# A change to a kernel

A Trainium2 kernel in raw Bass. Each change is traced through the code before it is run; then its result is given, and at the end why.

## The inputs

From the reference program:

~~~python
D_MODEL = 1024
BATCH = 1
SEQ = 1024
DEPTH = 1
CTX_LEN = 256
GRID_W = 64
D_MIX = D_MODEL
D_GMLP = D_MIX // 2
G_A = 4
GA_DIM = D_GMLP // G_A
CHUNK_A = 2 * GRID_W
D_MLSTM = D_MIX - D_GMLP
H_B = 4
HV = D_MLSTM // H_B
HK = HV // 2
D_QK = H_B * HK
CONV_W = 3
CHUNK_B = 128
N_GATES = 4 * H_B
D_IN = 2 * D_GMLP + 2 * D_QK + 2 * D_MLSTM + N_GATES
D_FF = 4 * D_MODEL
ALPHA = (2 * DEPTH) ** 0.25
BETA = (8 * DEPTH) ** -0.25
LN_EPS = 1e-5
_first_inputs = first_inputs
_narrow_inputs = first_inputs
DEPTH_2 = 2
HEAD_DIM = 64
ROT_DIM = HEAD_DIM // 4
ROPE_THETA = 500000.0
BLOCK = 128
NORM_EPS = 1e-6
RWKV_HEADS = 6
RWKV_WIDTH = RWKV_HEADS * HEAD_DIM
DECAY_RANK = 64
ICL_RANK = 64
GN_EPS = 64e-5
DECAY_SCALE = math.exp(-0.5)
DSA_HEADS = 4
DSA_WIDTH = DSA_HEADS * HEAD_DIM
IDX_HEADS = 8
IDX_DIM = 32
IDX_ROT_DIM = IDX_DIM // 4
DSA_TOPK = 256
DIL_WINDOWS = (128, 512, 2048)
DIL_RATES = (1, 4, 16)
DIL_GROUPS = 3
DIL_HEADS_PER_GROUP = 2
PLE_DIM = 256
def setup_inputs(seed=0):
    out = dict(first_inputs(seed))
    for name, value in second_inputs(seed + 1).items():
        if name != "x":
            out[name + "_2"] = value
    return out
def setup_inputs(seed=0):
    import zlib
    import numpy as np
    out = dict(_drawn_inputs(seed))
    spreads = {}
    factors = {'norm_g_2': 8.0,
     'rwkv_w_up_2': 200.0,
     'rwkv_a0_2': 8.0,
     'rwkv_a_up_2': 4.734,
     'rwkv_k_k_2': 200.0,
     'rwkv_k_a_2': 8.0,
     'rwkv_r_k_2': 5.496,
     'rwkv_ln_g_2': 200.0,
     'rwkv_ln_b_2': 200.0,
     'ple_norm_g_2': 200.0,
     'p_2': 57.995,
     'rwkv_w0_2': 39.774,
     'ple_w_gate_2': 64.0,
     'ple_w_proj_2': 58.278}
    for name, (base, spread) in spreads.items():
        noise = np.random.default_rng([zlib.crc32(name.encode()), seed]).standard_normal(out[name].shape)
        drawn = base * np.exp(spread * noise) if base else spread * noise
        out[name] = __import__('jax').numpy.asarray(drawn.astype(out[name].dtype))
    for name, factor in factors.items():
        out[name] = (out[name] * factor).astype(out[name].dtype)
    return out
~~~

## The kernel

This version passes the check below. Parts that the changes do not touch are left out, as marked.

~~~python
from collections import Counter
from contextlib import ExitStack
import math
import numpy as np
from itertools import chain, islice
import concourse.bass as bass
from concourse import mybir
F32 = mybir.dt.float32
U8 = mybir.dt.uint8
BF16 = mybir.dt.bfloat16
ALU = mybir.AluOpType
ACT = mybir.ActivationFunctionType
X = mybir.AxisListType.X
P = 128
D = 1024
KC = D // P
SEQ = 1024
# ... lines 18 to 21 left out
COL = 512
# ... lines 23 to 33 left out
START = 0
# ... lines 35 to 51 left out
    def sb(self, name, shape, dt=F32):
        return self.stack.enter_context(self.nc.sbuf_tensor(f"{self.name}_{name}", shape, dt))
# ... lines 54 to 101 left out
def front(nc, A, hT, hC, W):
    NA, NCH, G = NT + NTC, 4, 4
    HK = KC // 2
    with Phase(nc, "front") as ph:
        ident = ph.sb("ident", [P, P])
# ... lines 107 to 114 left out
        acc = ph.ps("acc", [P, 2, COL])
# ... lines 116 to 118 left out
        (cond_in, const_in, bias_in, padded, cond_silu, step, ada_made, part_out, cols_made, mod_ready, var_ready, sd_ready, normed, turned, placed) = (
            ph.sem(n) for n in names.split())
# ... lines 121 to 129 left out
        with ph.block() as block:
            @block.sync
            def _(sp):
# ... lines 133 to 139 left out
                sp.dma_start(ident[:, :], A["ident"]).then_inc(const_in, DMA)
# ... lines 141 to 160 left out
            def _(dve):
# ... lines 162 to 182 left out
                def part_copy(c):
                    dve.wait_ge(ada_made, START + c + 1)
                    dve.tensor_copy(part[:, c, :], acc[:, c % 2, :]).then_inc(part_out, 1)
# ... lines 186 to 272 left out
def mlstm_in(nc, A, S, hT, hC, WO):
# ... lines 274 to 288 left out
    with Phase(nc, "zin") as ph:
        wt, w_in = WO["wt"], WO["w_in"]
        ident, ones = ph.sb("ident", [P, P]), ph.sb("ones", [P, P])
        upto, fromon = ph.sb("upto", [P, P]), ph.sb("fromon", [P, P])
# ... lines 293 to 303 left out
        acc = ph.ps("acc", [P, 2, COL])
# ... lines 305 to 324 left out
        with ph.block() as block:
            @block.sync
            def _(sp):
                def keep(j):
                    n = TILES[j]
                    if j >= NTC:
# ... lines 331 to 333 left out
                        sp.dma_start(S["qT"][n], qkT[:, 0:2, off(n):off(n) + P]).then_inc(num_kept[j % 2], DMA)
# ... lines 335 to 352 left out
                for r, (c, n) in enumerate(ROUNDS):
                    if r in FIRST[1:5]:
                        sp.wait_ge(made, START + r)
# ... lines 356 to 387 left out
            def _(pe):
                hs = lambda n, k: hC[:, k, n * P:(n + 1) * P] if n < NTC else hT[:, k, (n - NTC) * P:(n - NTC + 1) * P]
                def round_(r):
# ... lines 391 to 404 left out
                    mm.then_inc(made, 1)
# ... lines 406 to 440 left out
                def second(j):
# ... lines 442 to 454 left out
                    mm.then_inc(scores, 1)
# ... lines 456 to 490 left out
            def _(act):
                def take(r):
# ... lines 493 to 496 left out
                    act.wait_ge(made, START + r + 1)
# ... lines 498 to 524 left out
                def exps(j):
                    i = lat_before(j)
                    act.wait_ge(gmask, START + i + 1)
                    act.wait_ge(num_made, START + i)
                    if i == 0:
                        for b in range(2):
                            act.wait_ge(row_kept[b], START + N_ADA // 2 * DMA)
                    for m in range(NJ):
                        ins = act.activation(wT[:, m, :], am[:, m, :], ACT.Exp, scale=-1.0, bias=a[:, TILES[j], m:m + 1])
                    ins.then_inc(wexp, 1)
# ... lines 535 to 568 left out
            def _(dve):
# ... lines 570 to 593 left out
                def spread(j):
# ... lines 595 to 597 left out
                    dve.tensor_tensor(diag[:, :, :], bc_mid(ident[:, :], NJ), bc_last(a[:, TILES[j], :], P), ALU.mult).then_inc(diag_a, 1)
                def maxima(j):
                    n = TILES[j]
                    dve.wait_ge(arow, START + j + 1)
                    if j >= NTC:
# ... lines 603 to 606 left out
                        dve.tensor_tensor(diag[:, :, :], bc_mid(ident[:, :], NJ), bc_last(sc[:, n, 1, :], P), ALU.mult).then_inc(diag_g, 1)
# ... lines 608 to 611 left out
                def masked(j):
# ... lines 613 to 616 left out
                def weigh(j):
                    i = lat_before(j)
                    dve.wait_ge(scores, START + i + 1)
# ... lines 620 to 689 left out
    return {"ident": ph.sb("ident", [P, P]), "wsT": ph.sb("wsT", [P, G_A, P]), "bs": ph.sb("bs", [P, G_A]), "rows": ph.sb("rows", [P, 3, 512]),
            "big": ph.sb("big", [P, 2, D]), "scale": ph.sb("scale", [P, KC]), "shift": ph.sb("shift", [P, KC]),
            "H": ph.sb("H", [P, NT, 2, H_B * HV]), "const_in": ph.sem("const_in")}
def mlstm_chain(nc, A, S, M, hT):
    NJ, NS_, FIRST_OWN = 2 * H_B, NT + 1, 3
    row = lambda q: S["mod"][0, q * D:(q + 1) * D]
    with Phase(nc, "chain") as ph:
# ... lines 697 to 699 left out
        qT = ph.sb("qT", [P, NT, 2, P])
# ... lines 701 to 712 left out
        with ph.block() as block:
            @block.sync
            def _(sp):
# ... lines 716 to 718 left out
                sp.dma_start(qT[:, :, :, :].rearrange("p n a t -> p n (a t)"), S["qT"][NTC:].rearrange("n p a t -> p n (a t)")).then_inc(qT_in, DMA)
# ... lines 720 to 829 left out
def mid(nc, A, S, ph, W, M, hT, Z):
    row = lambda q: S["mod"][0, q * D:(q + 1) * D]
    NG = G_A
    ident, wsT, bs, rows, big, scale, shift, H, const_in = (M[n] for n in "ident wsT bs rows big scale shift H const_in".split())
    w_out, w_ready = W["out"], W["ready"]
    uv, o = ph.sb("uv", [P, 3, 2, 512]), ph.sb("o", [P, 2, 512])
    st, mv, sd, nb = ph.sb("st", [P, 2, 5, 6]), ph.sb("mv", [P, 2, 5, 2]), ph.sb("sd", [P, 2, 5]), ph.sb("nb", [P, 2, 5])
# ... lines 837 to 847 left out
        ph.sem(n) for n in names)
    names = "turned taken_a taken_v wo_made summed var1 sd1 nb1 scaled1 x1_ready var2 sd2r nbr2 xn_ready".split()
    turned, taken_a, taken_v, wo_made, summed, var1, sd1, nb1, scaled1, x1_ready, var2, sd2r, nbr2, xn_ready = (ph.sem(n) for n in names)
# ... lines 851 to 860 left out
    with ph.block() as block:
# ... lines 862 to 915 left out
        def _(dve):
# ... lines 917 to 936 left out
            def slopes(n):
# ... lines 938 to 940 left out
                dve.scalar_tensor_tensor(nb[:, j, :], mv[:, j, :, 0], -1.0, sd[:, j, :], ALU.mult, ALU.mult).then_inc(nb0, 1)
# ... lines 942 to 1027 left out
        def _(act):
# ... lines 1029 to 1034 left out
            def groups(n):
# ... lines 1036 to 1039 left out
                act.activation(vn[:, j, :], uv[:, n % 3, 1, :], ACT.Identity, scale=sd[:, j, 4:5], bias=nb[:, j, 4:5]).then_inc(vn_scaled, 1)
# ... lines 1041 to 1087 left out
        def _(pe):
# ... lines 1089 to 1095 left out
            def turn(kind, n):
                k = turn_index(kind, n)
                pe.wait_ge(y_ready if kind == 1 else xn_ready, START + n + 1)
                if k >= 1:
                    pe.wait_ge(taken_a, START + k)
                    pe.wait_ge(taken_v, START + k)
                src = y if kind == 1 else xn
                for q in range(KC):
                    mm = pe.transpose(tr[:, q // 4, group(q % 4)], src[:, n % 2, group(q)], ident[:, :])
                mm.then_inc(turned, 1)
# ... lines 1106 to 1129 left out
def mlp(nc, A, S, hT, Z):
# ... lines 1131 to 1146 left out
    with Phase(nc, "mlp") as ph:
# ... lines 1148 to 1157 left out
        st, mv, sd, nb = ph.sb("st", [P, 2, 2, 6]), ph.sb("mv", [P, 2, 2]), ph.sb("sd", [P, 2]), ph.sb("nb", [P, 2])
        ss = ph.sb("ss", [P, NT])
        ident = ph.sb("ident", [P, P])
# ... lines 1161 to 1165 left out
        b_ready, xg_ready, gated, t_ready, var1, sd1, nb1, centered, x2_ready, sq, var2, sd2, rs2, xn_ready, turned, taken_a, taken_v = (ph.sem(n) for n in names)
# ... lines 1167 to 1187 left out
        with ph.block() as block:
            @block.sync
            def _(sp):
# ... lines 1191 to 1208 left out
                sp.dma_start(ident[:, :], A["ident"]).then_inc(const_in, DMA)
# ... lines 1210 to 1238 left out
            def _(dve):
# ... lines 1240 to 1338 left out
                def residual(n):
# ... lines 1340 to 1357 left out
                    dve.scalar_tensor_tensor(nb[:, j:j + 1], mv[:, j, 0:1], -1.0, sd[:, j:j + 1], ALU.mult, ALU.mult).then_inc(nb1, 1)
# ... lines 1359 to 1421 left out
            def _(act):
# ... lines 1423 to 1459 left out
                def recenter(n):
                    j = n % 2
                    act.wait_ge(nb1, START + n + 1)
                    act.activation(t[:, j, :], t[:, j, :], ACT.Identity, scale=sd[:, j:j + 1], bias=nb[:, j:j + 1]).then_inc(centered, 1)
# ... lines 1464 to 1519 left out
            def _(pe):
# ... lines 1521 to 1604 left out
                def turn(n, h, bank):
                    pe.wait_ge(xn_ready, START + n + 1)
                    if 2 * n + h >= 1:
                        pe.wait_ge(taken_a, START + (2 * n + h if n < 6 else n + 6))
                    if n == 7:
                        pe.wait_ge(taken_v, START + 1)
                    if n >= 6:
                        pe.wait_ge(pair_summed, START + 28)
                    for q in range(4):
                        mm = pe.transpose(bk[:, bank, group(q)], xn[:, group(4 * h + q)], ident[:, :])
                    mm.then_inc(turned, 1)
# ... lines 1616 to 1626 left out
def first_block(nc, A, S, hT, Z):
    with Phase(nc, "mid") as ph:
# ... lines 1629 to 1635 left out
        M = mid_buffers(ph)
# ... lines 1637 to 1660 left out
HD = 64
# ... lines 1662 to 1671 left out
DSA_H = 4
IDX_H, IDX_D = 8, 32
TOPK = 256
# ... lines 1675 to 1700 left out
class Opening:
# ... lines 1702 to 1704 left out
        self.L, self.V, self.low, self.high = L, V, low, high
        self.zc, self.kk = rwkv_buffers(hT)
        self.spare = rwkv_spare(L["spare"])
    def tensor(self, pe):
# ... lines 1709 to 1712 left out
        pe.transpose(self.low[:, 0:P], self.zc[:, 0, 4 * RW:4 * RW + P], self.L["ident"][:, :]).then_inc(s["wd_turned"], 1)
# ... lines 1714 to 1795 left out
def rwkv(nc, A, S, l, hT, Z, L, W, ph):
    NG = 3
    LV = 5
    with ph:
        O = L["opening"]
        V = rwkv_constants(A, l, L["early"])["views"]
        ident = L["ident"]
# ... lines 1803 to 1832 left out
        both = (slice(0, 64), slice(64, 128))
        T_of = lambda n, h, pr: Tb[pr, n % 2, h // 2, 0, h % 2, :]
        TT_of = lambda n, h, pr: Tb[pr, n % 2, h // 2, 1, h % 2, :]
        with ph.block() as block:
            @block.sync
            def _(sp):
# ... lines 1839 to 1848 left out
                sp.dma_start(W["pT"][:, :, :], A["pT_2"][l].rearrange("(k p) t -> p k t", p=P)).then_inc(W["loaded"][2], DMA)
# ... lines 1850 to 1885 left out
            def _(dve):
# ... lines 1887 to 1940 left out
                def mask(n, h):
                    dve.wait_ge(scores, START + n * RWH + h + 1)
                    if n >= 2:
                        dve.wait_ge(last_made, START + n - 1)
                    dve.tensor_tensor(mT[:, n % 2, h, :, :], blocks(bk[:, (3, 0, 1, 2, 3, 0)[h], 0:4 * HD]), masks[:, :, :], ALU.mult).then_inc(masked, 1)
                def first_pairs(n, g):
                    L = mT[:, n % 2, 2 * g:2 * g + 2, 0, :]
                    dve.wait_ge(masked, START + n * RWH + 2 * g + 2)
# ... lines 1949 to 2002 left out
            def _(act):
# ... lines 2004 to 2018 left out
                def exps(m):
                    act.wait_ge(ex_ready, START + m + 1)
                    act.activation(fn[:, :], f[:, 0, :], ACT.Exp, scale=-1.0).then_inc(fn_ready, 1)
                    act.wait_ge(fn_ready, START + m + 1)
                    yield
                    for q in range(0, 6, 2):
                        ins = act.activation(f[:, q:q + 2, :], f[:, q:q + 2, :], ACT.Exp)
                        if q == 4:
                            ins.then_inc(f_ready, 1)
                        yield
# ... lines 2029 to 2031 left out
                def take_dv(n):
                    act.wait_ge(dv_made, START + n + 1)
                    act.wait_ge(ext_ready, START + n + 1)
                    act.activation(wv[:, n % 3, :, 0:HD], heads(bk[:, 4, 0:RW]), ACT.Copy).then_inc(dv_ready, 1)
# ... lines 2036 to 2042 left out
                def take_S(n, c):
                    pr, po = half(c)
                    act.wait_ge(zeroed, START + 1)
                    act.wait_ge(S_made, START + 2 * n + c + 1)
                    act.activation(St[po, :], bk[po, 6, 0:RW], ACT.Copy).then_inc(S_ready, 1)
# ... lines 2048 to 2054 left out
                def take_first(n, g):
                    act.wait_ge(T_turned, START + NG * n + g + 1)
                    act.activation(Tb[:, n % 2, g, 0, :, :], blocks(bk[:, 1 + g, 0:2 * HD]), ACT.Copy).then_inc(t_out, 1)
                def take_T(n, k):
                    g = k % NG
                    act.wait_ge(t_made, START + n * K + k + 1)
                    if k < K - NG:
                        act.activation(Tb[:, n % 2, g, :, :, :].rearrange("p a h t -> p (a h t)"), bk[:, 2 + k % 2, 0:4 * HD], ACT.Copy).then_inc(t_out, 1)
                    else:
                        act.activation(Tb[:, n % 2, g, 1, :, :], blocks(bk[:, 2 + k % 2, 2 * HD:4 * HD]), ACT.Copy).then_inc(t_out, 1)
# ... lines 2065 to 2102 left out
            def _(pe):
                def turn_low(m):
# ... lines 2105 to 2109 left out
                    pe.transpose(bk[:, 7, 0:P], zc[:, m % 4, 4 * RW:4 * RW + P], ident[:, :]).then_inc(wd_turned, 1)
# ... lines 2111 to 2122 left out
                def turns(n):
                    pe.wait_ge(x4_ready, START + n + 1)
                    pe.wait_ge(t_out, START + (K + NG) * n)
                    for q in range(NG):
                        for m in range(4):
                            mm = pe.transpose(bk[:, q, m * P:(m + 1) * P], x4[:, m, q * P:(q + 1) * P], ident[:, :])
                        mm.then_inc(turned, 1)
                def score(n, g):
# ... lines 2131 to 2133 left out
                    else:
                        pe.wait_ge(masked, START + RWH * n + 2)
                    for q in range(2):
                        for po in both:
                            for pr, bank in zip(both, banks):
                                mm = pe.matmul(bk[po, bank, q * P:(q + 1) * P], xT[pr, g, 2 + q, po], xT[pr, g, 0:2, po], start=True, stop=True)
                                if q and po is both[1]:
                                    mm.then_inc(scores, 1)
                def turn_first(n, g):
                    pe.wait_ge(TT_first, START + NG * n + g + 1)
                    pe.wait_ge(masked, START + RWH * n + 3 + g)
# ... lines 2145 to 2148 left out
                def make_P(n, k):
                    g = k % NG
                    pe.wait_ge(t_out, START + (K + NG) * n + k + 1)
                    if k == 0:
                        pe.wait_ge(masked, START + RWH * (n + 1))
# ... lines 2154 to 2169 left out
                def values(n):
                    v = heads(part(n, 2))
                    if n >= 1:
                        pe.wait_ge(r2_ready, START + n)
                    for h in range(RWH):
                        for pr in both:
                            mm = pe.matmul(bk[pr, 4, col(h)], mT[pr, n % 2, h, 2, :], v[pr, h, :], start=True, stop=True)
                    mm.then_inc(dv_made, 1)
# ... lines 2178 to 2188 left out
                def outputs(n):
# ... lines 2190 to 2195 left out
                    for h in range(RWH):
                        for pr in both:
                            pe.matmul(bk[pr, 7, col(h)], mT[pr, n % 2, h, 1, :], uw[pr, h, 0:HD], start=h == 0, stop=False, skip_group_check=True)
                        for pr in both:
                            pe.matmul(bk[pr, 7, col(h)], mT[pr, n % 2, h, 3, :], v[pr, h, :], start=False, stop=False, skip_group_check=True)
                def chunks(n, hs):
                    v = heads(part(n, 2))
                    for h in hs:
                        at = col(h)
                        for pr, po in (half(0), half(1)):
                            pe.matmul(bk[pr, 4, at], uw[pr, h, HD:P], mT[pr, n % 2, h, 1, :], start=True, stop=False)
                            pe.matmul(bk[po, 6, at], be[pr, n % 3, at], uw[pr, h, 0:HD], start=h == 0, stop=False, skip_group_check=True)
                        for pr, po in (half(0), half(1)):
                            pe.matmul(bk[pr, 4, at], rf[pr, n % 3, at], ident[pr, pr], start=False, stop=True)
                            pe.matmul(bk[po, 6, at], ke[pr, n % 3, at], v[pr, h, :], start=False, stop=False, skip_group_check=True)
                        for pr, po in (half(0), half(1)):
                            mm = pe.matmul(bk[pr, 5, at], uw[pr, h, HD:P], be[pr, n % 3, at], start=True, stop=True)
                    if hs[-1] == RWH - 1:
                        mm.then_inc(last_made, 1)
                def carry(n, c):
                    pr, po = half(c)
# ... lines 2217 to 2221 left out
                    for h in range(RWH):
                        pe.matmul(bk[pr, 7, col(h)], r2[pr, col(h)], St[pr, col(h)], start=False, stop=h == RWH - 1, skip_group_check=True)
                        mm = pe.matmul(bk[po, 6, col(h)], tr[pr, col(h)], St[pr, col(h)], start=False, stop=h == RWH - 1, skip_group_check=True)
# ... lines 2225 to 2242 left out
                for n in range(NT + 1):
# ... lines 2244 to 2250 left out
                    if behind:
                        values(n - 1)
# ... lines 2253 to 2262 left out
                    if n < NT:
# ... lines 2264 to 2266 left out
                        for k in range(K):
                            if k + 1 < K:
                                make_P(n, k + 1)
                            next(rest, None)
# ... lines 2271 to 2280 left out
T0 = TOPK // P
NS = NT - T0
BISECT = 32
def dsa_search(ph, B, sc):
    mid, cnt, w = ph.sb("mid", [P, NS]), ph.sb("cnt", [P, NS]), ph.sb("w", [P, NS])
    ge, lt = ph.sb("ge", [P, NS], U8), ph.sb("lt", [P, NS], U8)
    over = [ph.sb(f"over{q}", [P, (q + T0 + 1) * P], U8) for q in range(NS)]
    step, passed = ph.sem("search_step"), ph.sem("search_passed")
    lo, hi = B["lo"], B["hi"]
# ... lines 2290 to 2316 left out
            s(dve.tensor_scalar(mid[:, :], mid[:, :], 0.5, None, ALU.mult))
            s.end()
    return search
TILE_ORDER = list(range(T0)) + list(range(NT - 1, T0 - 1, -1))
def dsa_attend(nc, A, S, l_, hT, Z, L_, B, sc, rph):
    NM = NT * DSA_H
    R = rwkv_constants(A, l_, L_["early"])
    with Phase(nc, "datt") as ph:
        room = Z["room"]
        ident, causal = L_["ident"], B["causal"]
# ... lines 2327 to 2335 stand in the diff
        po = ph.ps("po", [P, 2, 512])
        ones_set, step, gstep, made, masked, expd, turned, pT_ready, o_made, inv_ready, o_read, row_done, chosen, mask_ready = (
            ph.sem(n) for n in ("ones_set step gstep made masked expd turned pT_ready o_made inv_ready o_read row_done chosen "
                                "mask_ready").split())
        stored = L_["y2_stored"]
        O = L_["opening"] = Opening(rph, L_, hT, R["views"], acc[:, 0, 1, :], acc[:, 1, 1, :])
        groups = []
        for m in range(NM):
# ... lines 2344 to 2349 stand in the diff
            @block.sync
            def _(sp):
                for dst, src in R["first"]:
                    sp.dma_start(dst, src).then_inc(L_["rw_first"], DMA)
                sp.wait_ge(L_["kk_stored"], START + DMA)
                for m in range(4):
                    rwkv_rows(sp, S, hT, L_["rw_in"], m)
                for dst, src in R["const"]:
                    sp.dma_start(dst, src).then_inc(L_["rw_const"], DMA)
                sp.wait_ge(L_["last_stored"], START + 3 * DMA)
                for i, t in enumerate(TILE_ORDER):
                    sp.wait_ge(row_done, START + i + 1)
                    sp.dma_start(S["y2"][t * P:(t + 1) * P, :], o[:, i % 2, :, :].rearrange("p h c -> p (h c)")).then_inc(stored[i % 2], DMA)
            @block.tensor
            def _(pe):
# ... lines 2365 to 2379 stand in the diff
                    pe.wait_ge(expd, START + m + 1)
# ... lines 2381 to 2387 stand in the diff
                    i, h = m // DSA_H, m % DSA_H
                    t = TILE_ORDER[i]
                    pe.wait_ge(pT_ready, START + k + 1)
# ... lines 2391 to 2423 stand in the diff
                def s(ins):
                    count[0] += 1
                    ins.then_inc(gstep, 1)
                    gp.wait_ge(gstep, START + count[0])
                gp.memset(ones[:, :], 1.0).then_inc(ones_set, 1)
                for i, t in enumerate(TILE_ORDER):
                    L, j = (t + 1) * P, i % 2
                    mk = mask[:, j, :]
                    if i >= 2:
                        gp.wait_ge(masked, START + DSA_H * (i - 1))
                    if t < T0:
# ... lines 2435 to 2438 left out
                    gp.wait_ge(chosen, START + i - T0 + 1)
# ... lines 2440 to 2442 left out
            def _(dve):
# ... lines 2444 to 2448 left out
                def choose(i):
                    t, j = TILE_ORDER[i], i % 2
                    L, q = (t + 1) * P, t - T0
                    x, lo, hi = sc[q], B["lo"][:, q:q + 1], B["hi"][:, q:q + 1]
                    g, p_ = gt[:, j, 0:L], pre[:, j, 0:L]
                    if i >= T0 + 2:
                        dve.wait_ge(mask_ready, START + i - 1)
                    s(dve.tensor_scalar(g, x[:, :], hi, 0.0, ALU.is_gt, ALU.add, accum_out=need[:, :]))
                    s(dve.tensor_scalar(need[:, :], need[:, :], -1.0, float(TOPK), ALU.mult, ALU.add))
                    yield
                    s(dve.scalar_tensor_tensor(cand[:, 0:L], x[:, :], lo, g, ALU.is_gt, ALU.subtract))
                    yield
                    s(dve.tensor_tensor_scan(p_, ones[:, 0:L], cand[:, 0:L], 0.0, ALU.mult, ALU.add))
                    yield
                    dve.scalar_tensor_tensor(p_, p_, need[:, 0:1], cand[:, 0:L], ALU.is_le, ALU.mult).then_inc(chosen, 1)
                    dve.wait_ge(chosen, START + i - T0 + 1)
                    yield
                def attend(m):
# ... lines 2467 to 2476 stand in the diff
                    dve.wait_ge(expd, START + DSA_H * (i + 1))
                    ls = l[:, DSA_H * i:DSA_H * (i + 1)]
                    dve.reciprocal(ls, ls).then_inc(inv_ready, 1)
                    if i >= 2:
                        dve.wait_ge(stored[i % 2], START + i // 2 * DMA)
                    dve.wait_ge(inv_ready, START + i + 1)
                    dve.tensor_tensor(o[:, i % 2, :, :], po[:, i % 2, 0:256].rearrange("p (h c) -> p h c", h=DSA_H), bc_last(ls, HD), ALU.mult).then_inc(o_read, 1)
# ... lines 2484 to 2499 stand in the diff
                rows_out(NT - 1)
                for _ in opening:
                    pass
            @block.scalar
# ... lines 2504 to 2525 stand in the diff
    if RATES[gi] == 1:
        return [(slice(0, P), slice(0, NT), rows.rearrange("(n p) c -> p n c", p=P))]
    if RATES[gi] == 4:
        v = rows.rearrange("(b j r) c -> b j r c", r=4, j=P)
        return [(slice(0, P), slice(b, NT, 2), v[b]) for b in range(2)]
    v = rows.rearrange("(j n m) c -> m j n c", n=NT, m=2)
    return [(slice(64 * m, 64 * m + 64), slice(0, NT), v[m]) for m in range(2)]
def dil_buffers(Z):
    room = Z["room"]
    return carve(room, 0, [3 * NT, 6, HD]).rearrange("p (g n) h c -> p g n h c", g=3), carve(room, 9216, [3, 2 * P]), carve(room, 9984, [3 * NT, 2, 8])
# ... lines 2536 to 2539 left out
def dil_rows(sp, S, Z, L, gi):
    z = dil_buffers(Z)[0]
    for q in range(3):
        c = DIL0 + 384 * q + P * gi
        for pr, ns, src in dil_views(S["z2"][1:SEQ + 1, :][:, c:c + P], gi):
# ... lines 2545 to 2559 left out
def dilated(nc, A, S, l, Z, L, W):
    NG = 3
    with Phase(nc, "dil") as ph:
        z, masks, cs = dil_buffers(Z)
        ident = L["ident"]
        qk = carve(L["spare"], 0, [2, 2, NT, P])
        att = carve(L["early"], 0, [4, 2, 2 * P])
        pT = carve(L["spare"], 4096, [2, 4, P])
# ... lines 2568 to 2571 left out
        po = ph.ps("po", [P, 512])
        turned_qk, qk_ready = (ph.sem(n) for n in "turned_qk qk_ready".split())
        roped = L["roped"]
        made, masked, expd, turned_p, pT_ready, o_made, o_out, stored = (
            ph.sem(n) for n in "made masked expd turned_p pT_ready o_made o_out stored".split())
        const_in, in_ = L["dil_const"], L["dil_in"]
        NM = NG * NT
# ... lines 2579 to 2582 left out
        with ph.block() as block:
# ... lines 2584 to 2596 left out
            def _(dve):
                def take_scores(m):
                    mk = masks[:, 0, :] if has_prev(m) else masks[:, 2 if m // NT == 2 else 1, P:]
                    a, w = m % 4, wide(m)
                    dve.wait_ge(made, START + m + 1)
# ... lines 2602 to 2604 left out
                    for h in range(2):
                        ins = dve.tensor_tensor_reduce(att[:, a, h, 0:w], pa[:, m % 2, h, 0:w], mk, -float(HD) ** -0.5, BIG, ALU.add, ALU.min,
                                                       o[:, gi, n, P + h:P + h + 1])
                    ins.then_inc(masked, 1)
                def take_o(m):
# ... lines 2610 to 2612 left out
                    dve.tensor_copy(o[:, gi, n, 0:P], po[:, 0:P]).then_inc(o_out, 1)
# ... lines 2614 to 2616 left out
                for m in range(-2, NM):
                    if m + 2 < NM:
# ... lines 2619 to 2621 left out
                take_o(NM - 1)
            @block.scalar
            def _(act):
                def take_qk(j):
                    gi, n = divmod(2 * j, NT)
                    act.wait_ge(turned_qk, START + j + 1)
                    if gi == 2:
                        act.wait_ge(made, START + NT)
                    act.activation(qk[:, gi % 2, :, n:n + 2, :], pq[:, :, :, :].rearrange("p n q t -> p q n t"), ACT.Copy).then_inc(qk_ready, 1)
                def exps(m):
                    gi, n = divmod(m, NT)
                    w = wide(m)
                    act.wait_ge(masked, START + m + 1)
                    for h in range(2):
                        ins = act.activation(att[:, m % 4, h, 0:w], att[:, m % 4, h, 0:w], ACT.Exp, scale=-1.0, bias=o[:, gi, n, P + h:P + h + 1],
                                             accum_out=o[:, gi, n, P + 2 + h:P + 3 + h])
                    ins.then_inc(expd, 1)
                def take_pT(m):
# ... lines 2640 to 2643 left out
                    act.activation(pT[:, m % 2, 0:2 * k, :], pt[:, m % 2, 0:2 * k, :], ACT.Copy).then_inc(pT_ready, 1)
                take_qk(0)
                take_qk(1)
                for m in range(-1, NM):
                    if m + 1 < NM:
                        exps(m + 1)
                    if m >= 0:
                        take_pT(m)
                    if m >= 0 and m % 2 == 0 and m // 2 + 2 < NM // 2:
                        take_qk(m // 2 + 2)
            @block.tensor
            def _(pe):
                def turn_qk(j):
# ... lines 2657 to 2660 left out
                    for i in range(2):
                        for q in range(2):
                            mm = pe.transpose(pq[:, i, q, :], z[:, gi, n + i, 2 * q:2 * q + 2, :].rearrange("p h c -> p (h c)"), ident[:, :])
                    mm.then_inc(turned_qk, 1)
                def scores(m):
                    gi, n = divmod(m, NT)
                    pe.wait_ge(qk_ready, START + m // 2 + 1)
                    if m >= 2:
                        pe.wait_ge(masked, START + m - 1)
                    first = n - 1 if has_prev(m) else n
                    for h in range(2):
                        pr = slice(64 * h, 64 * h + 64)
                        mm = pe.matmul(pa[:, m % 2, h, 0:wide(m)], qk[pr, gi % 2, 0, n, :],
                                       qk[pr, gi % 2, 1, first:n + 1, :].rearrange("p n t -> p (n t)"), start=True, stop=True)
                    mm.then_inc(made, 1)
                def turn_p(m):
                    k = wide(m) // P
                    pe.wait_ge(expd, START + m + 1)
                    if m >= 2:
                        pe.wait_ge(pT_ready, START + m - 1)
                    for h in range(2):
                        for b in range(k):
                            mm = pe.transpose(pt[:, m % 2, k * h + b, :], att[:, m % 4, h, b * P:(b + 1) * P], ident[:, :])
                    mm.then_inc(turned_p, 1)
                def values(m):
                    gi, n = divmod(m, NT)
                    k = wide(m) // P
                    pe.wait_ge(in_[gi][1], START + n_in(gi) * DMA)
                    pe.wait_ge(pT_ready, START + m + 1)
                    if m >= 1:
                        pe.wait_ge(o_out, START + m)
                    for h in range(2):
                        for b in range(k):
                            mm = pe.matmul(po[:, h * HD:(h + 1) * HD], pT[:, m % 2, k * h + b, :], z[:, gi, n + 1 - k + b, 4 + h, :],
                                           start=b == 0, stop=b == k - 1)
                    mm.then_inc(o_made, 1)
                pe.wait_ge(const_in, START + 2 * DMA)
                turn_qk(0)
                scores(0)
                turn_qk(1)
                scores(1)
                for m in range(NM):
                    if m % 2 == 0 and m // 2 + 2 < NM // 2:
                        turn_qk(m // 2 + 2)
                    if m + 2 < NM:
                        scores(m + 2)
                    turn_p(m)
                    if m >= 1:
                        values(m - 1)
                values(NM - 1)
def tail(nc, A, S, l, ph, W, hT, Z, L, out):
    last = out is not None
    ident = L["ident"]
# ... lines 2714 to 2733 left out
    mstep, exped, mix_ready, scaled_y, merged, turned, taken_a, taken_v, proj_made, projected, wo_made, x1_half, x1_ready, sq1, var1, sd1, rs1, xa_ready = (
        ph.sem(n) for n in names)
# ... lines 2736 to 2749 left out
    with ph.block() as block:
# ... lines 2751 to 2814 left out
        def _(dve):
# ... lines 2816 to 2830 left out
            def center(n):
# ... lines 2832 to 2842 left out
                dve.tensor_scalar(v6[:, j, :], v6[:, j, :], 1.0 / HD, GN_EPS, ALU.mult, ALU.add).then_inc(var3, 1)
            def spread(n):
# ... lines 2845 to 2847 left out
                dve.tensor_tensor(heads(yc[:, j, :]), heads(yc[:, j, :]), bc_last(v6[:, j, :], HD), ALU.mult).then_inc(normed, 1)
            def merge(n):
# ... lines 2850 to 2852 left out
                dve.tensor_tensor(Y.rearrange("p (b h c) -> p b h c", b=3, h=2), yd[:, n, :, 0:P].rearrange("p b (h c) -> p b h c", h=2),
                                  ew[:, n, :, :].unsqueeze(3).to_broadcast([P, 3, 2, HD]), ALU.mult).then_inc(scaled_y, 1)
# ... lines 2855 to 2985 left out
        def _(pe):
            def turn(kind, n, ready, src):
                k = turn_index(kind, n)
                pe.wait_ge(ready, START + n + 1)
                if kind == 1:
                    pe.wait_ge(blended, START + n + 1)
                if k >= 1:
                    pe.wait_ge(taken_a, START + k)
                    pe.wait_ge(taken_v, START + k)
                for q in range(KC):
                    mm = pe.transpose(tr[:, q // 4, (q % 4) * P:(q % 4 + 1) * P], src[:, q * P:(q + 1) * P], ident[:, :])
                mm.then_inc(turned, 1)
# ... lines 2998 to 3051 left out
def win2(nc, A, S, l, hT, Z, L, B, sc):
    CHUNKS = WIN_CHUNKS
    NCH, LOCAL, RING = len(CHUNKS), 3, 3
# ... lines 3055 to 3060 left out
    groups = [(t, c, hq) for t in range(T0, NT) for c in range(0, (t + 1) * P, COL) for hq in range(2)]
    EARLY = 5
    with Phase(nc, "win2") as ph:
# ... lines 3064 to 3068 left out
        ot, kk, ident, causal = B["ot"], B["kk"], L["ident"], B["causal"]
        zp = ph.sb("zp", [P, NT, RW])
        rl = ph.sb("rl", [P, 4, 2, COL])
        acc = ph.ps("acc", [P, RING, COL])
        tp = ph.ps("tp", [P, 4, P])
        pair = ph.ps("pair", [P, 4, COL])
        last_stored, kk_stored = L["last_stored"], L["kk_stored"]
        (const_in, mu_in, made, evicted, roped, turned, placed, scored, relu, summed, ranged, rstep, zp_in, gstep, dstep, g_shifted, d_shifted, shaped, n6_ready,
         root, kk_ready) = (ph.sem(n) for n in ("const_in mu_in made evicted roped turned placed scored relu summed ranged rstep zp_in gstep dstep "
# ... lines 3078 to 3091 left out
        with ph.block() as block:
            @block.sync
            def _(sp):
                def load(i):
                    if i >= 2:
                        sp.wait_ge(made, START + (i - 1) * NT)
# ... lines 3098 to 3105 left out
                sp.dma_start(ident[:, :], A["ident"]).then_inc(const_in, DMA)
# ... lines 3107 to 3111 left out
                for i, (kind, c, w) in enumerate(CHUNKS):
# ... lines 3113 to 3129 left out
                    sp.dma_start(tiles(z2, slice(c, c + w)), ot[:, j, :, 0:w]).then_inc(stored[j], DMA)
                kind, c, w = CHUNKS[-1]
                for t0, t1 in ((0, 4), (4, 6)):
                    sp.wait_ge(evicted, START + (NCH - 1) * NT + t1)
                    sp.dma_start(tiles(z2[t0 * P:t1 * P, :], slice(c, c + w)), ot[:, slot(NCH - 1), t0:t1, 0:w]).then_inc(last_stored, DMA)
                sp.wait_ge(kk_ready, START + 1)
                sp.dma_start(tiles(S["kk"], slice(0, RW)), kk[:, :, :]).then_inc(kk_stored, DMA)
                sp.wait_ge(evicted, START + NCH * NT)
                sp.dma_start(tiles(z2[6 * P:SEQ, :], slice(c, c + w)), ot[:, slot(NCH - 1), 6:NT, 0:w]).then_inc(last_stored, DMA)
# ... lines 3139 to 3141 left out
            def _(pe):
                def half(i, t, q0):
# ... lines 3144 to 3151 left out
                    if q0 > 0:
                        mm.then_inc(made, 1)
                def turn(n, a, b, dup):
                    t, j = n % NT, n // NT
                    if n == 0:
                        pe.wait_ge(const_in, START + 3 * DMA)
                    pe.wait_ge(roped, START + j + 1)
                    if n >= 1:
                        pe.wait_ge(placed, START + n)
                    pe.transpose(tp[:, 0, :], ot[:, j, t, a:a + P], ident[:, :])
                    pe.transpose(tp[:, 1, :], ot[:, j, t, b:b + P], ident[:, :])
                    pe.transpose(tp[:, 2, :], dup[:, t, :, :], ident[:, :]).then_inc(turned, 1)
# ... lines 3164 to 3190 left out
            def _(act):
                def evict(i, t):
# ... lines 3193 to 3195 left out
                    act.wait_ge(made, START + u + 1)
                    if i >= LOCAL + 2 and t == 0:
                        act.wait_ge(stored[j], START + (i - LOCAL) // 2 * DMA)
                    if kind == "idx":
                        act.activation(ot[:, 0, t, 0:288], z[:, 0:288], ACT.Copy)
                        act.activation(B["iw"][:, t, :], z[:, 288:296], ACT.Copy, scale=float(IDX_H) ** -0.5).then_inc(evicted, 1)
                    elif kind == "qkv":
                        act.activation(ot[:, 1, t, 0:320], z[:, 0:320], ACT.Copy)
                        act.activation(B["v"][:, t, :], z[:, 320:384], ACT.Copy).then_inc(evicted, 1)
                    elif kind == "dg":
                        act.activation(B["g"][:, t, :], z[:, 0:256], ACT.Silu).then_inc(evicted, 1)
                    else:
                        act.activation(ot[:, j, t, 0:w], z[:, 0:w], ACT.Silu if kind == "gate" else ACT.Copy).then_inc(evicted, 1)
                def place(n, qT, kT):
# ... lines 3210 to 3212 left out
                    act.activation(kT[:, at], tp[:, 2, :], ACT.Copy).then_inc(placed, 1)
# ... lines 3214 to 3254 left out
            def _(dve):
# ... lines 3256 to 3283 left out
                def limits(t):
                    x, q = sc[t - T0], t - T0
                    dve.wait_ge(summed, START + count[1])
                    dve.tensor_reduce(B["lo"][:, q:q + 1], x[:, :], X, ALU.min).then_inc(ranged, 1)
                    dve.tensor_reduce(B["hi"][:, q:q + 1], x[:, :], X, ALU.max).then_inc(ranged, 1)
# ... lines 3289 to 3316 left out
def layer(nc, A, S, l, hT, Z, out):
    with Phase(nc, "layer") as lp:
        early, spare = lp.sb("early", [P, 2880]), lp.sb("spare", [P, 9324])
        L = {"early": early, "spare": spare, "roped": [lp.sem(f"roped{gi}") for gi in range(3)],
             "y1_stored": [lp.sem(f"y1_stored{b}") for b in range(4)], "y2_stored": [lp.sem(f"y2_stored{b}") for b in range(2)], "ident": lp.sb("ident", [P, P]), "rw_in": [lp.sem(f"rw_in{b}") for b in range(4)],
# ... lines 3322 to 3324 left out
        with ExitStack() as st:
            sb = lambda n, sh: st.enter_context(nc.sbuf_tensor(f"{n}_{l}", sh, F32))
            B = {"qT": sb("d_qT", [P, 2, SEQ]), "kT": sb("d_kT", [P, SEQ]), "iqT": sb("d_iqT", [P, 2, SEQ]), "ikT": sb("d_ikT", [P, SEQ]),
# ... lines 3328 to 3334 left out
        with Phase(nc, "tail") as ph:
            W = {"proj": ph.sb("w_proj", [P, 2, D]), "pT": ph.sb("pT", [P, 2, SEQ]), "loaded": [ph.sem(f"w_loaded{k}") for k in range(3)]}
# ... lines 3337 to 3367 left out
    orders = []
# ... lines 3369 to 3383 left out
    S = scratch(nc)
# ... lines 3385 to 3407 left out
~~~

## The check

Each version is built for the chip and then run in the instruction-level simulator with its race detector on. The run must end, and the outputs must be finite and agree with the reference within bounds. A version can fail by a data race, a semaphore race, a deadlock, NaN or inf, wrong values, a read of memory that it has not written, or a refusal by the build. The simulator fills memory that was never written with NaN and refuses most reads of bytes that still belong to an earlier tile.

## Change 1, to the kernel above

~~~diff
--- before.py
+++ after.py
@@ -2327,9 +2327,9 @@
         gt, pre, mask = (carve(room, q * 2 * SEQ, [2, SEQ]) for q in range(3))
         cand, ones = room[:, 6 * SEQ:7 * SEQ], room[:, 7 * SEQ:8 * SEQ]
         need = ph.sb("need", [P, 1])
-        att = ph.sb("att", [P, 3, SEQ])
+        att = ph.sb("att", [P, 4, SEQ])
         nm, l = ph.sb("nm", [P, NM]), ph.sb("l", [P, NM])
-        pT = ph.sb("pT", [P, 2, 4, P])
+        pT = ph.sb("pT", [P, 4, 4, P])
         o = carve(room, 8 * SEQ, [2, DSA_H, HD])
         acc = ph.ps("acc", [P, 2, 2, COL])
         tp = ph.ps("tp", [P, 2, 4, P])
@@ -2344,6 +2344,7 @@
             t = TILE_ORDER[m // DSA_H]
             for b0 in range(0, t + 1, 4):
                 groups.append((m, b0, min(4, t + 1 - b0)))
+        LAG = 2
         LATE = next(DSA_H * i for i in range(T0, NT) if (TILE_ORDER[i] + 1) * P <= COL)
         upto = lambda m: sum(1 for g in groups if g[0] <= m)
         with ph.block() as block:
@@ -2365,15 +2366,16 @@
                 def keep_busy(j, n):
                     for _ in range(n):
                         pe.matmul(po[:, j, 256:512], B["v"][:, 0:2, :].rearrange("p b c -> p (b c)"), B["g"][:, 0, :], start=True, stop=True)
-                def scores(m):
-                    t, h = TILE_ORDER[m // DSA_H], m % DSA_H
+                def scores(p):
+                    t = TILE_ORDER[p // 2]
                     L = (t + 1) * P
-                    pr = slice(64 * (h % 2), 64 * (h % 2) + 64)
-                    if m >= 2:
-                        pe.wait_ge(masked, START + m - 1)
+                    if p >= 1:
+                        pe.wait_ge(masked, START + 2 * p)
                     for c in range(0, L, COL):
                         w = min(COL, L - c)
-                        mm = pe.matmul(acc[:, m % 2, c // COL, 0:w], B["qT"][pr, h // 2, t * P:(t + 1) * P], B["kT"][pr, c:c + w], start=True, stop=True)
+                        for h in range(2):
+                            pr = slice(64 * h, 64 * h + 64)
+                            mm = pe.matmul(acc[:, h, c // COL, 0:w], B["qT"][pr, p % 2, t * P:(t + 1) * P], B["kT"][pr, c:c + w], start=True, stop=True)
                     mm.then_inc(made, 1)
                 def turn(k):
                     m, b0, nb = groups[k]
@@ -2381,7 +2383,7 @@
                     if k >= 2:
                         pe.wait_ge(pT_ready, START + k - 1)
                     for b in range(nb):
-                        mm = pe.transpose(tp[:, k % 2, b, :], att[:, m % 3, (b0 + b) * P:(b0 + b + 1) * P], ident[:, :])
+                        mm = pe.transpose(tp[:, k % 2, b, :], att[:, m % 4, (b0 + b) * P:(b0 + b + 1) * P], ident[:, :])
                     mm.then_inc(turned, 1)
                 def values(k):
                     m, b0, nb = groups[k]
@@ -2391,33 +2393,29 @@
                     if b0 == 0 and h == 0 and i >= 2:
                         pe.wait_ge(o_read, START + i - 1)
                     for b in range(nb):
-                        mm = pe.matmul(po[:, i % 2, h * HD:(h + 1) * HD], pT[:, k % 2, b, :], B["v"][:, b0 + b, :], start=b0 + b == 0, stop=b0 + b == t)
+                        mm = pe.matmul(po[:, i % 2, h * HD:(h + 1) * HD], pT[:, k % 4, b, :], B["v"][:, b0 + b, :], start=b0 + b == 0, stop=b0 + b == t)
                     if h == DSA_H - 1 and b0 + nb == t + 1:
                         mm.then_inc(o_made, 1)
-                def busy_after(m):
-                    i, h = m // DSA_H, m % DSA_H
-                    if i < 2 and h < DSA_H - 1:
-                        keep_busy(i % 2, 8 if m == 2 * DSA_H - 2 else 2)
                 scores(0)
-                scores(1)
                 keep_busy(0, 16)
                 opening = O.tensor(pe)
                 k = 0
-                for m in range(NM):
-                    if m + 2 < NM:
-                        scores(m + 2)
-                    while k < len(groups) and groups[k][0] == m:
-                        turn(k)
-                        if k >= 1:
-                            values(k - 1)
-                            if groups[k - 1][0] != m:
-                                busy_after(m - 1)
-                        k += 1
-                    if m in (LATE, LATE + 1, LATE + 2):
-                        if m == LATE:
+                for p in range(NM // 2):
+                    if LATE // 2 <= p < LATE // 2 + 3:
+                        if p == LATE // 2:
                             pe.wait_ge(masked, START + LATE)
                         next(opening)
-                values(k - 1)
+                    if p + 1 < NM // 2:
+                        scores(p + 1)
+                    while k < len(groups) and groups[k][0] // 2 == p:
+                        turn(k)
+                        if k >= LAG:
+                            values(k - LAG)
+                        k += 1
+                    if p < DSA_H:
+                        keep_busy(p // 2, 8 if p == DSA_H - 1 else 2)
+                for q in range(len(groups) - LAG, len(groups)):
+                    values(q)
             @block.gpsimd
             def _(gp):
                 count = [0]
@@ -2467,10 +2465,10 @@
                     i = m // DSA_H
                     L = (TILE_ORDER[i] + 1) * P
                     dve.wait_ge(mask_ready, START + i + 1)
-                    dve.wait_ge(made, START + m + 1)
-                    if m >= 3:
-                        dve.wait_ge(turned, START + upto(m - 3))
-                    dve.tensor_tensor_reduce(att[:, m % 3, 0:L], acc[:, m % 2, :, :].rearrange("p a n -> p (a n)")[:, 0:L], mask[:, i % 2, 0:L],
+                    dve.wait_ge(made, START + m // 2 + 1)
+                    if m >= 4:
+                        dve.wait_ge(turned, START + upto(m - 4))
+                    dve.tensor_tensor_reduce(att[:, m % 4, 0:L], acc[:, m % 2, :, :].rearrange("p a n -> p (a n)")[:, 0:L], mask[:, i % 2, 0:L],
                                              -float(HD) ** -0.5, BIG, ALU.add, ALU.min, nm[:, m:m + 1]).then_inc(masked, 1)
                 def rows_out(i):
                     dve.wait_ge(o_made, START + i + 1)
@@ -2484,16 +2482,19 @@
                     dve.wait_ge(o_read, START + i + 1)
                     dve.tensor_tensor(o[:, i % 2, :, :].rearrange("p h c -> p (h c)"), o[:, i % 2, :, :].rearrange("p h c -> p (h c)"),
                                       B["g"][:, TILE_ORDER[i], :], ALU.mult).then_inc(row_done, 1)
-                DVE_AT = {1: 1, 2: 1, 3: 2, 4: 1, 5: 3}
+                DVE_AT = {2: 1, 3: 1, 4: 1, 5: 2, 6: 1, 7: 1}
                 opening = O.vector(dve)
                 dve.wait_ge(ones_set, START + 1)
                 steps = chain.from_iterable(choose(i) for i in range(T0, NT))
                 for m in range(NM):
                     i, h = m // DSA_H, m % DSA_H
                     attend(m)
-                    if not (i == 1 and h < 2):
+                    if m == 1:
+                        for _ in range(4):
+                            next(steps)
+                    if m in (3, 5) or i >= T0:
                         next(steps, None)
-                    if h == 1 and i >= 1:
+                    if h == DSA_H - 1 and i >= 1:
                         rows_out(i - 1)
                     for _ in range(DVE_AT.get(m - LATE, 0)):
                         next(opening)
@@ -2504,22 +2505,23 @@
             def _(act):
                 def exps(m):
                     t = TILE_ORDER[m // DSA_H]
-                    a = att[:, m % 3, 0:(t + 1) * P]
+                    a = att[:, m % 4, 0:(t + 1) * P]
                     act.wait_ge(masked, START + m + 1)
                     act.activation(a, a, ACT.Exp, scale=-1.0, bias=nm[:, m:m + 1], accum_out=l[:, m:m + 1]).then_inc(expd, 1)
                 def take(k):
                     nb = groups[k][2]
                     act.wait_ge(turned, START + k + 1)
-                    act.activation(pT[:, k % 2, 0:nb, :], tp[:, k % 2, 0:nb, :], ACT.Copy).then_inc(pT_ready, 1)
+                    act.activation(pT[:, k % 4, 0:nb, :], tp[:, k % 2, 0:nb, :], ACT.Copy).then_inc(pT_ready, 1)
                 opening = O.scalar(act)
                 exps(0)
+                exps(1)
                 k = 0
                 for m in range(NM):
-                    if m + 1 < NM:
-                        exps(m + 1)
                     while k < len(groups) and groups[k][0] == m:
                         take(k)
                         k += 1
+                    if m + 2 < NM:
+                        exps(m + 2)
                     if LATE <= m < LATE + 5:
                         next(opening)
 def dil_views(rows, gi):
~~~

### Trace

1. The diff, hunk by hunk.
   - `att` goes from 3 to 4 slots and `pT` from 2 to 4. PSUM `acc`, `tp`, `po` keep 4+2+2 banks.
   - `LAG = 2` is new.
   - `scores` takes a pair p of heads; `made` counts pairs; the wait becomes `masked >= 2p`.
   - `turn` reads `att[:, m % 4]`; `values` reads `pT[:, k % 4]`.
   - `busy_after` and `scores(1)` go. The PE loop runs over p, with `next(opening)` ahead of `scores(p + 1)`, values lagging by 2, and `keep_busy(p // 2, ...)` for p < 4.
   - `attend` waits on `made >= m//2 + 1` and `turned >= upto(m - 4)`.
   - The `DVE_AT` keys, the places of `next(steps)` and of `rows_out` move.
   - ACT: slots mod 4, and exps runs two ahead, issued after the takes.

2. Constants. TILE_ORDER is 0,1,7,6,5,4,3,2 and NM = 32. Groups per head in TILE_ORDER are 1,1,2,2,2,2,1,1, so there are 48. LATE = 24 (tile 3, 512 columns), which is p = 12.

3. Scores. Head m = 2p + h: the old plane `h // 2` of `qT` equals `p % 2`, and the row half is h. p = 0 gives heads 0,1; p = 1 gives 2,3; p = 15 gives 30,31. `acc[:, h]` equals the `acc[:, m % 2]` that `attend` reads. The columns in c order also match.

4. Do two row tiles meet in one bank? The Trainium skill's PSUM page forbids different row tiles in the same bank at once. Here the sequence is bank (0,0), (1,0), (0,1), (1,1): each half keeps its own two banks. The single increment on the last matmul covers the pair, because the TensorE page states that matmuls complete in program order.

5. Overwriting `acc`. `scores(p)` waits for `masked >= 2p`. p = 1 needs attends 0 and 1, and p = 15 needs attends 0..29. Both readers of the previous pair are done, by `pe.wait_ge(masked, START + 2 * p)`.

6. `att` slots. `attend(4)` writes slot 0 after `turned >= upto(0)` = 1, and `attend(31)` waits for `upto(27)`. The transposes of m-4 have then finished; they waited on `expd`, so the exp over that slot has also finished. Closed by the `upto(m - 4)` wait.

7. `pT` slots: can `take(k)` overwrite what `values(k-4)` still reads? The PE order is turn(k-1), values(k-3), turn(k). `take(k)` waits for `turned >= k+1`, raised by turn(k)'s last transpose, behind values(k-4). Order is held. For `tp`, turn(k) waits for `pT_ready >= k-1`, so take(k-2) is finished.

8. Values at the ends. k = 2 issues values(0); k = 47 issues values(45); the closing loop issues 46 and 47. A head's two groups stay consecutive, so its accumulation in `po` has no foreign start between them once keep_busy has ended.

9. `keep_busy` starts clear the bits of the whole bank, and a DVE read of that bank at the same time would collide.
   - After p = 0 and 1 it writes bank 0. values(3), which raises `o_made` to 1, comes only in p = 2.
   - After p = 2 and 3 it writes bank 1. values(7), which raises `o_made` to 2, comes in p = 4.
   - Columns 256:512 leave the results alone. Tile 1's two-block sums each sit inside one `values` call. No open group is hit and no reader of that bank is active.

10. `rows_out(i-1)` at m = 4i+3 waits for `o_made >= i`. The last group of tile i-1 is turned in p = 2i-1, and its values come within p = 2i, even with two groups in that pair. p = 2i needs only `masked` up to 4i+2 and the exps behind it, all issued before. `rows_out(6)` at m = 31 uses p = 14, and `rows_out(7)` the tail. For reuse, values of tile j wait for `o_read >= j-1`, from `rows_out(j-2)` at m = 4j-1; `attend(4j-1)` needs scores(2j-1), issued in p = 2j-2. No cycle.

11. `choose`: each has four yields. m = 1 runs four, finishing choose(2); m = 3 and 5 add two; from m = 8 there is one per head. Before attend(4i), 4i-2 have run and 4i-4 are needed: 6 against 4 at i = 2, 26 against 24 at i = 7. choose(4) starts with the ninth, at m = 10, and waits for `mask_ready >= 3`, which attend(8) already had. GpSimd's mask for i = 2 needs `masked >= 4` and `chosen >= 1`, both reachable.

12. ACT/PE cycle? exps(m+2) comes after take(m). At p, PE turns heads 2p and 2p+1, needing exps(2p+1), issued in ACT's iteration 2p-1 after takes of pair p-1. For p = 0 these are the two leading exps. No cycle.

13. Opening. PE's first step at p = 12 waits for `masked >= 24`, so the second banks of `acc` are free; later pairs use only the first banks. PE steps at p = 12, 13, 14 now stand before the next scores.
    - Could they wait on work behind those scores? The first printed instruction is a transpose of `zc`, whose rows SP loads; lines 1709 to 1712, which include its waits, are left out.
    - The second step at p = 13 can rely on ACT iterations 24 and 25 and on DVE to m = 27. The third can rely on ACT to 27 and DVE to 29, five DVE steps, as many as before.
    - The second step formerly had four DVE steps available and now has two; whether it needs more is unseen.

14. DVE opening steps move one head later, matching the deeper exps. A step at m = 26 waiting on ACT iteration 24 finds exps(26) satisfied by attend(26). m = 30 likewise reaches ACT iteration 28. Seven are stepped inside and the rest are drained by `for _ in opening`.

15. Space: `att` 16384 and `pT` 8192 bytes, plus small columns, come to about 24.8 KB per partition. `win2`, which also holds B, sc and the layer buffers, allocates `zp` 12288 and `rl` 16384, 28672 bytes. The full total cannot be formed, but this phase appears no larger.

16. The riskiest new access is the `pT` write by `take(k)` under the lag, closed by `act.wait_ge(turned, START + k + 1)` with turn(k) after values(k-4). The remaining doubt is the unseen opening waits, where a cycle would hang. No printed line shows one, so the forecast is that the version passes.

Verdict before the run: it passes the check (chance of passing: 85 in 100).

### Result

The version passed the check. It also gave the right result on a Trainium2 chip.

## Why change 1 passed

A near version failed with a data race:

~~~text
PsumBankConflict: PSUM bank conflict (core 0): DVE READ(datt_po) and the earlier PE WRITE(datt_po) both use PSUM bank 6, partitions 0-31, and nothing orders them: the earlier instruction is PE instruction #3582 and engine DVE is only synchronized with PE instructions through #3580.
Prior Instruction I-10837 :  PE Matmult out=[dt.float32@datt_po_set+256:[[1024, 128], [1, 256]]] in=[dt.float32@d_g_0_set:[[2048, 128], [1, 256]], dt.float32@d_v_0_set:[[512, 128], [1, 128]]] start_tensor_calc=True stop_tensor_calc=True tile_size=(128, 128) tile_position=(0, 0) 
[cut]
~~~

From that version to this one:

~~~diff
--- before.py
+++ after.py
@@ -2402,4 +2402,8 @@
                 k = 0
                 for p in range(NM // 2):
+                    if LATE // 2 <= p < LATE // 2 + 3:
+                        if p == LATE // 2:
+                            pe.wait_ge(masked, START + LATE)
+                        next(opening)
                     if p + 1 < NM // 2:
                         scores(p + 1)
@@ -2410,9 +2414,5 @@
                         k += 1
                     if p < DSA_H:
-                        keep_busy(0, 8 if p == DSA_H - 1 else 2)
-                    if LATE // 2 <= p < LATE // 2 + 3:
-                        if p == LATE // 2:
-                            pe.wait_ge(masked, START + LATE)
-                        next(opening)
+                        keep_busy(p // 2, 8 if p == DSA_H - 1 else 2)
                 for q in range(len(groups) - LAG, len(groups)):
                     values(q)
@@ -2483,5 +2483,5 @@
                     dve.tensor_tensor(o[:, i % 2, :, :].rearrange("p h c -> p (h c)"), o[:, i % 2, :, :].rearrange("p h c -> p (h c)"),
                                       B["g"][:, TILE_ORDER[i], :], ALU.mult).then_inc(row_done, 1)
-                DVE_AT = {1: 1, 2: 1, 3: 2, 4: 1, 5: 3}
+                DVE_AT = {2: 1, 3: 1, 4: 1, 5: 2, 6: 1, 7: 1}
                 opening = O.vector(dve)
                 dve.wait_ge(ones_set, START + 1)
~~~

The easiest place to break is the `po` bank that `keep_busy` writes. Its columns 256:512 touch no result, but they share a PSUM bank with the columns that `rows_out` reads.

With `LAG = 2`, tile 0's last `values(3)` runs in p = 2 and raises `o_made` to 1. DVE's `rows_out(0)` may then read `po[:, 0]`, and nothing orders it against a later filler write to that bank (the `values` that reuse it wait for `o_read`). The passing line is `keep_busy(p // 2, 8 if p == DSA_H - 1 else 2)`. With it, `keep_busy` in the loop writes bank 0 only in p = 0 and 1, ahead of `values(3)`. It writes bank 1 in p = 2 and 3, ahead of `values(7)` in p = 4, which raises `o_made` to 2. Matmuls complete in program order, as the Trainium skill's TensorE page states, so each increment covers the fillers.

The near version had `keep_busy(0, ...)`, which writes bank 0 in p = 2 and 3 too. The message shows that: a PE write at `datt_po_set+256`, plane 0, PSUM bank 6 after four `acc` and two `tp` banks. DVE is ordered only through #3580, likely the matmul that raised `o_made`; #3582 is likely a filler of p = 2. The rule, one bank and quadrant at a time for unordered engines, stands in the message and on the PSUM page.

The trace in hindsight. The forecast was right. Step 9 decided it: its p = 2 and p = 4 recount correctly, and they exclude the near version's collision, although step 16 named the `pT` write as riskiest.

Step 11, "4i-2 have run", with "26 against 24 at i = 7": 26 calls are made by then, but six `choose` generators of four yields give only 24 steps; two calls do nothing. Its conclusion stands.

Step 14, "DVE opening steps move one head later": the fourth step moves from m = 27 to 29, the seventh from 29 to 31, and the eighth leaves the loop.

Steps 13 and 15 rested on left-out lines (the opening's waits, the space total); the pass settles both for this build.

To carry over. When pipelining moves the matmuls that signal a PSUM bank's reader, recheck each filler write to that bank and quadrant: every one must be issued before the signalling matmul or wait until the reader is done, even if it touches other columns.
